# A change to a kernel

A Trainium2 kernel in Tile. Each change is traced through the code before it is run; then its result is given, and at the end why.

## The inputs

From the reference program:

~~~python
D_MODEL = 1024
BATCH = 1
SEQ = 256
DEPTH = 1
GRID_W = 64
CTX_LEN = 256
EPS = 1e-6
POS_BASE = 10000.0
N_MOD = 6
GLA_HEADS = 4
GLA_DK = 64
GLA_DV = 128
GLA_RANK = 16
GLA_GATE_NORM = 16.0
GLA_CHUNK = 64
GLA_QK_W = GLA_HEADS * GLA_DK
GLA_V_W = GLA_HEADS * GLA_DV
HY_WIDTH = D_MODEL - GLA_V_W
HY_ORDER = 2
HY_BANDS = 16
HY_EMB = 2 * HY_BANDS + 1
HY_HIDDEN = 64
HY_SHORT = 3
HY_MIN_DECAY = math.log(1e-2) / 1.5
HY_MAX_DECAY = math.log(1e-2) / 0.3
HY_FILTER_SCALE = 0.02
PROJ_SPLITS = (GLA_QK_W, 2 * GLA_QK_W, 2 * GLA_QK_W + GLA_V_W, 2 * GLA_QK_W + 2 * GLA_V_W,
               2 * GLA_QK_W + 2 * GLA_V_W + GLA_RANK, 2 * GLA_QK_W + 2 * GLA_V_W + 2 * GLA_RANK)
D_IN = 2 * GLA_QK_W + 2 * GLA_V_W + 2 * GLA_RANK + (HY_ORDER + 1) * HY_WIDTH
N_EXPERTS = 16
EC_FACTOR = 2
D_EXPERT = 1024
DEPTH_2 = 2
HEAD_DIM = 64
MLA_HEADS = 8
MLA_Q_RANK = 256
MLA_KV_RANK = 128
MLA_NOPE = 64
MLA_ROPE = 32
MLA_V = 64
DSA_HEADS = 4
IDX_HEADS = 8
IDX_DIM = 32
DIL_HEADS = 4
def setup_inputs(seed=0):
    out = dict(first_inputs(seed))
    for name, value in second_inputs(seed + 1).items():
        if name != "x":
            out[name + "_2"] = value
    return out
def setup_inputs(seed=0):
    import zlib
    import numpy as np
    out = dict(_drawn_inputs(seed))
    spreads = {}
    factors = {'c_ctx': 3.165,
     'norm_mix_g': 3.926,
     'gla_ba_f': 4.954,
     'gla_ba_b': 5.014,
     'gla_norm_g': 6.502,
     'hy_conv_b': 3.17,
     'hy_freq': 5.948,
     'norm_ffn_g': 4.985,
     'mla_q_norm_2': 8.0,
     'mla_kv_norm_2': 6.723,
     'router_group_b_2': 8.0,
     'router_expert_b_2': 8.0}
    for name, (base, spread) in spreads.items():
        noise = np.random.default_rng([zlib.crc32(name.encode()), seed]).standard_normal(out[name].shape)
        drawn = base * np.exp(spread * noise) if base else spread * noise
        out[name] = jnp.asarray(drawn.astype(out[name].dtype))
    for name, factor in factors.items():
        out[name] = (out[name] * factor).astype(out[name].dtype)
    return out
~~~

## The kernel

This version passes the check below. Parts that the changes do not touch are left out, as marked.

~~~python
import math
from contextlib import ExitStack, contextmanager, nullcontext
from collections import deque
from itertools import chain, cycle
import numpy as np
import concourse.bass as bass
import concourse.bacc as bacc
import concourse.tile as tile
from concourse import mybir
from concourse.bass_utils import run_bass_kernel_spmd
from concourse.masks import make_identity
F32 = mybir.dt.float32
BF = mybir.dt.bfloat16
# ... lines 14 to 20 left out
D = 1024
NRING = 3
NR = 9
NX = 4
RB1 = 9
RB2 = 7
ORDERED = {getattr(mybir.EngineType, e) for e in ("PE", "DVE", "Activation", "Pool")}
# ... lines 28 to 37 stand in the diff
ALPHA = (2.0 * 2) ** 0.25
TWO_PI = 2.0 * math.pi
C1 = 6.28125
C2 = float(np.float32(TWO_PI - C1))
DIL = (1, 4, 16)
ROOMS = (("HTh HTl", 2048), ("m2", 1024), ("lae", 512), ("modc dcy", 32), ("sc", 16), ("sel", 4),
# ... lines 44 to 59 left out
VEC2_OFF = {n: 16 * i for i, (n, _) in enumerate(VEC2_ROWS)}
def run(*gens, ratio=1):
    gens = list(gens)
    while gens:
        for i, g in enumerate(list(gens)):
            for _ in range(1 if i == 0 and len(gens) > 1 else ratio):
# ... lines 66 to 70 left out
def mix(a, b, n):
    i = 0
    for _ in a:
# ... lines 74 to 77 left out
def shape_constants():
# ... lines 79 to 115 left out
    mats = [Lf, Lf - Lf[:, reff], Lb, Lb - Lb[:, refb],
            (same & (s > tt)) * g, (same & (s < tt)) * g,
            (s > tt) * g, (s < tt) * g, np.full((128, 128), g),
            (s <= tt) * 1.0, np.ones((128, 128))]
# ... lines 120 to 129 left out
    c["masks"] = np.stack(ms, 0).reshape(4, 2, 128, 256).transpose(2, 0, 1, 3).reshape(128, 2048).astype(mybir.dt.np(BF))
# ... lines 131 to 133 left out
    sel = np.zeros((128, 2, 2), f)
    for nb in range(2):
        for base in (0, 64):
            for i in range(2):
                sel[base + 32 * nb + i, nb, i] = 1.0
    c["sel"] = sel.reshape(128, 4)
# ... lines 140 to 146 left out
class K:
    def __init__(self, ctx, tc, A, dbg=None):
# ... lines 149 to 153 left out
        for i in range(NR):
# ... lines 155 to 161 left out
    def room(self, i, shape, dt=F32, name="room"):
        if i == XT2:
            return self.b2.tile(shape, dt, name=name, tag="xT2")
        return (self.ring if i < NR else self.ring2 if i < NR + NX else self.ringb).tile(shape, dt, name=name, tag=f"w{i}")
# ... lines 166 to 176 left out
    def ps(self, name="ps", b=None, hold=False):
        while b is None or b in self.held:
# ... lines 179 to 183 left out
    def free(self, pt):
        self.held = {b: t for b, t in self.held.items() if t is not pt}
    def slot(self):
        self.rc = (self.rc + 1) % NRING
        return self.room(self.rc, [128, 2048], name="w")
# ... lines 189 to 200 left out
    def fetch(self, *where):
        for t in where:
            if isinstance(t, int):
                self.turn.append(t)
            self.where.append(t)
            self.fetch_one()
    def fetch_one(self):
# ... lines 208 to 210 left out
        while not self.where:
            t = self.turn.pop(0)
# ... lines 213 to 219 left out
    def next_w(self):
        if not self.ahead:
            self.fetch_one()
        return self.ahead.popleft()
    def split(self, hi, lo, src, scale=None, eng=None):
        nc = self.nc
        if scale is None:
            nc.scalar.activation(hi, src, AF.Copy)
            (eng or nc.vector).tensor_tensor(lo, src, hi.bitcast(F32), ALU.subtract)
        else:
            nc.scalar.activation(hi, src, AF.Copy, scale=scale)
            nc.vector.scalar_tensor_tensor(lo, src, scale, hi.bitcast(F32), op0=ALU.mult, op1=ALU.subtract)
# ... lines 232 to 242 left out
    def w_rows(self, *rows, room=None):
        t = self.slot() if room is None else room
# ... lines 245 to 250 left out
    def copy(self, out, in_, scale=None):
        self.flip ^= 1
        if self.flip:
            if scale is None:
# ... lines 255 to 257 left out
        else:
            self.nc.scalar.activation(out, in_, AF.Copy, scale=1.0 if scale is None else scale)
    def mm(self, out, lhsT, rhs, start=True, stop=True):
        self.nc.tensor.matmul(out, lhsT, rhs, start=start, stop=stop)
# ... lines 262 to 264 left out
    def rsq(self, v, scale, eps, name):
        y = self.small(list(v.shape), name + "y", dt=I32)
        for _ in self.rsq_steps(y, v, scale, eps, name):
            pass
        return y.bitcast(F32)
    def rsq_steps(self, y, v, scale, eps, name):
# ... lines 271 to 280 left out
        yield
        nc.vector.tensor_scalar(y, b, -1, 0x5f3759df - 2 ** 31, op0=ALU.mult, op1=ALU.add)
        yield
        y = y.bitcast(F32)
# ... lines 285 to 296 stand in the diff
                                              ap=[[0, 128], [1, n]]))
    def consts(self):
        nc, cp = self.nc, self.cp
        self.z6 = self.room(6, [128, 1664], name="mats")
        self.warm = self.m1.tile([128, 512], BF, name="warm")
        nc.vector.memset(self.warm, 0.0)
        pt = self.m1.tile([1, 1], F32, name="sin0")
        nc.scalar.activation(pt, self.warm[0:1, 0:1], AF.Sin)
# ... lines 305 to 310 left out
    def keep_warm(self, n, b=None):
        if not n:
            return
        pt = self.ps("warm", b)
        for _ in range(n):
            self.mm(pt, self.warm[:, 0:128], self.warm)
# ... lines 317 to 322 left out
    def consts_late(self):
        nc, A, cp = self.nc, self.A, self.cp
        self.identb = cp.tile([128, 128], BF, name="identb")
# ... lines 326 to 340 left out
    def mods_load(self):
# ... lines 342 to 347 left out
        self.sel = p.tile([128, 4], F32, name="sel")
        nc.gpsimd.dma_start(self.sel, A["k_sel"])
# ... lines 350 to 357 left out
    def mods(self, m, cols, room):
# ... lines 359 to 361 left out
        for kp in range(4):
            src = self.A["w_ada"][0, kp * 256:(kp + 1) * 256, m * D:(m + 1) * D].rearrange("(k p) c -> p k c", p=128)
            if room[kp] is None:
# ... lines 365 to 378 left out
        for nb in range(2):
# ... lines 380 to 384 left out
        for k in range(8):
            self.mm(pt[:, 2 * k:2 * k + 2], row[:, (k % 4) * 128:(k % 4 + 1) * 128],
                    self.sel[:, 2 * (k // 4):2 * (k // 4) + 2])
        nc.vector.tensor_copy(cols, pt[:, :16].rearrange("p (k i) -> p k i", i=2))
        yield
    def mods_x(self, mods, tags, ahead=()):
        nc, p, A = self.nc, self.m1, self.A
        accs, ahead = {}, deque(ahead)
        def load(m, kp):
            src = A["w_ada"][0, kp * 256:(kp + 1) * 256, m * D:(m + 1) * D].rearrange("(k p) c -> p k c", p=128)
            if not tags:
                w = self.w(src, [128, 2, D])
                if ahead:
                    self.fetch(*ahead.popleft())
# ... lines 399 to 402 left out
        def add(m, kp, out, wt):
            if kp == 0:
                accs[m] = p.tile([128, D], F32, name="modacc", tag=("idft", "modacc")[m % 2])
            acc = accs[m]
            for kk in range(2):
                c = self.siluc[:, 2 * kp + kk:2 * kp + kk + 1]
                if kp == kk == 0:
                    nc.vector.tensor_scalar(acc, wt[:, kk, :], c, None, op0=ALU.mult)
                else:
                    nc.vector.scalar_tensor_tensor(acc, wt[:, kk, :], c, acc, op0=ALU.mult, op1=ALU.add)
        def end(m, out):
            acc = accs[m]
            if out.shape[1] == 8:
                pt = self.ps("modt")
                for k in range(8):
                    self.mm(pt[:, k:k + 1], acc[:, k * 128:(k + 1) * 128], self.ones[:, 0:1])
                nc.vector.tensor_add(out.rearrange("p (n j) -> p n j", n=2), pt[:, :8].rearrange("p (n j) -> p n j", n=2),
                                     self.badaT[:, 2 * m:2 * m + 2])
            else:
                for nb in range(2):
                    r = 2 * m + nb
                    pt = self.ps("modb")
                    cs = slice(nb * 512, (nb + 1) * 512)
                    nc.vector.scalar_tensor_tensor(acc[0:12, cs], self.bada, self.ident[0:12, r:r + 1], acc[0:12, cs],
                                                   op0=ALU.mult, op1=ALU.add)
                    self.mm(pt, self.ones, acc[:, cs])
# ... lines 429 to 532 left out
    def mixer1(self):
# ... lines 534 to 537 left out
                m1.tile([128, n], F32, name="room", tag=tag)
# ... lines 539 to 542 left out
        room = [m1.tile([128, 2, D], F32, name="wmod", tag=t) for t in ("HTh", "Q8", "HTl")]
        room.append(self.room(4, [128, 2, D], name="wmod"))
        room = [[r[:, j] for j in range(2)] for r in room]
        room0 = [self.hip.tile([128, D], F32, name="wmod", tag="wl", bufs=3) for _ in range(3)]
        room0 += [m1.tile([128, D], F32, name="wmod", tag=t) for t in ("m2", "idft")]
        with self.tc.manual_schedule(engines={mybir.EngineType.PE}):
# ... lines 549 to 571 left out
            def stats():
                nc.gpsimd.tensor_add(x[:, 0], x[:, 0], pos[0])
                for nb in range(2):
                    cs = slice(nb * 512, (nb + 1) * 512)
# ... lines 576 to 645 left out
        def cols(pts):
# ... lines 647 to 653 left out
            def low(k0, wl):
                for k in range(2):
                    for c, i, pt in pts:
                        self.mm(pt, wl[:, k, c * 128:(c + 1) * 128], hTh[i][:, k0 + k], start=False,
                                stop=(k0 + k == 7))
                yield
            return high, low
        def toks(acc, tiles):
# ... lines 662 to 668 left out
            def low(k0, wl):
                for k in range(2):
                    for i in tiles:
                        ts = slice(i % 2 * 128, (i % 2 + 1) * 128)
                        self.mm(acc[i], hTh[i // 2][:, k0 + k, ts], wl[:, k], start=False, stop=(k0 + k == 7))
                yield
# ... lines 675 to 893 left out
        def gla_out(sct):
# ... lines 895 to 906 left out
            def outs(t):
                po = [self.ps("o") for _ in range(2)]
# ... lines 909 to 929 left out
            def transposed(t):
# ... lines 931 to 933 left out
                ts = slice(t * 128, (t + 1) * 128)
# ... lines 935 to 951 left out
        mats = self.z6[:, 0:1152].rearrange("p (m c) -> p m c", m=9)
        nc.sync.dma_start(mats, A["k_mats"][:, 0:1152].rearrange("p (m c) -> p m c", m=9))
        both = self.cp.tile([128, 2, 128], F32, name="tri")
# ... lines 955 to 960 stand in the diff
        nc.sync.dma_start(gm, A["k_glamask"].rearrange("p (a b) -> p a b", a=2))
        nc.sync.dma_start(wr, A["w_router"].rearrange("p (k e) -> p k e", k=8))
        wa = m1.tile([33, 512], F32, name="wa", tag="lae")
# ... lines 964 to 984 left out
        self.fetch(7, 3, 8)
# ... lines 986 to 1000 left out
        def w_out_hy():
            for k in (4, 5, 6, 7):
                wh, wl = self.halves(wo[k // 2][:, k % 2])
                for part in range(2):
                    for t in range(2):
                        ts = slice(t * 128, (t + 1) * 128)
                        for nb in range(2):
                            if k == 4 and part == 0:
                                po[t, nb] = self.ps("wo", 2 + 2 * t + nb)
                            cs = slice(nb * 512, (nb + 1) * 512)
                            if part == 0:
                                self.mm(po[t, nb], yTh[:, k, ts], wh[:, cs], start=(k == 4), stop=False)
                                self.mm(po[t, nb], yTl[:, k, ts], wh[:, cs], start=False, stop=False)
                            else:
                                self.mm(po[t, nb], yTh[:, k, ts], wl[:, cs], start=False, stop=False)
                        yield
        def w_out_gla():
# ... lines 1018 to 1023 left out
            def end(t, nb, ss):
                ts, cs, pt = slice(t * 128, (t + 1) * 128), slice(nb * 512, (nb + 1) * 512), po[t, nb]
                for k in range(4):
                    self.mm3(pt, (yTh[:, k, ts], yTl[:, k, ts]), [a[:, cs] for a in w[k]], start=False, stop=(k == 3))
                tm = m1.tile([128, 512], F32, name="wot", tag=("lae", "aT")[nb])
                nc.vector.tensor_mul(tm, pt, m2[:, cs])
                nc.vector.tensor_add(x[:, t, cs], x[:, t, cs], tm)
                nc.scalar.activation(tm, x[:, t, cs], AF.Square, accum_out=ss)
# ... lines 1032 to 1040 left out
        for k in range(8):
            self.mm(pt[:, 0:16], self.ones, wrb[:, k, 0:16], start=(k == 0), stop=(k == 7))
# ... lines 1043 to 1100 left out
    def moe1(self, order):
# ... lines 1102 to 1105 left out
            q.tile([128, 2048], F32, name="room", tag=tag)
        xh = self.b2.tile([128, 2, D], F32R, name="xh1", tag="y2")
        xl = self.b2.tile([128, 2, D], F32R, name="xl1", tag="xT2")
# ... lines 1109 to 1116 left out
        for t in range(2):
            tm = xr[:, t]
            r = self.rs[t].bitcast(F32)
            nc.scalar.activation(xh[:, t], x[:, t], AF.Copy, scale=r)
            nc.scalar.activation(tm, x[:, t], AF.Copy, scale=r)
            nc.gpsimd.tensor_tensor(xl[:, t], tm, xh[:, t].bitcast(F32), ALU.subtract)
# ... lines 1123 to 1130 left out
            nc.vector.match_replace(wk, m8, src, -1.0)
            src = wk
        self.keep_warm(W3)
# ... lines 1134 to 1145 stand in the diff
        xsTs, Gs, Ss = {}, {}, {}
        def gather(gg):
            S = q.tile([128, 2, 8, 32], F32R, name="S1", tag="y1")
            for t in range(2):
                nc.vector.tensor_tensor(S[:, t], self.iota[:, None, 32:64].to_broadcast([128, 8, 32]),
                                        key[:, t, 8 * gg:8 * gg + 8, None].to_broadcast([128, 8, 32]), ALU.is_equal)
            xsT = q.tile([128, 8, 256], F32, name="xsT1", tag="xsT1")
            Ss[gg] = S.rearrange("p t e c -> p t (e c)").bitcast(F32)
            for i in range(2):
                xsTs[2 * gg + i] = xsT[:, :, i * 128:(i + 1) * 128]
            Sv = S.rearrange("p t e c -> p t (e c)")
            for b in range(4):
                pt = self.ps("ga")
                for j in range(2):
                    k = 2 * b + j
                    for i, (src, t) in enumerate(((xh, 0), (xl, 0), (xh, 1), (xl, 1))):
                        self.mm(pt[:, j * 256:(j + 1) * 256], src[:, t, k * 128:(k + 1) * 128], Sv[:, t],
                                start=(i == 0), stop=(i == 3))
                for j in range(2):
                    k = 2 * b + j
                    if j:
                        nc.vector.tensor_scalar(xsT[:, k, :], pt[:, j * 256:(j + 1) * 256], self.scf[:, k:k + 1],
                                                self.mcf[:, 0, k:k + 1], op0=ALU.mult, op1=ALU.add)
                    else:
                        nc.scalar.activation(xsT[:, k, :], pt[:, j * 256:(j + 1) * 256], AF.Identity,
                                             scale=self.scf[:, k:k + 1], bias=self.mcf[:, 0, k:k + 1])
                yield
# ... lines 1173 to 1189 left out
        extra = [q.tile([128, 2048], F32, name="wx", tag=t) for t in ("dilf", "hh1")]
        self.ssx = self.sm.tile([128, 2, 2], F32, name="ssx")
        self.fetch(*range(NR, NR + 5), (self.rc + 1) % NRING, NR + 5, (self.rc + 2) % NRING, self.rc, *range(NR + 6, NR + RB1), *extra)
        first = gather(0)
        for _ in range(2):
            next(first)
        order.__exit__(None, None, None)
        for g in range(4):
# ... lines 1198 to 1200 left out
            pg = [self.ps("pg") for _ in range(2)]
            pu = [self.ps("pu") for _ in range(2)]
            for kp in range(4):
                for pp in (pg, pu):
                    wt = [self.next_w() for _ in range(4)]
                    for kk in range(2):
                        k = 2 * kp + kk
                        for nb in range(2):
                            for e in range(4):
                                self.mm(pp[nb][32 * e:32 * e + 32, :], xsT[:, k, e * 32:(e + 1) * 32],
# ... lines 1211 to 1226 left out
            if g == 1:
                run(gather(1))
                onehot(1)
            py = [self.ps("py") for _ in range(2)]
            for kp in range(4):
                wt = [self.next_w() for _ in range(4)]
# ... lines 1233 to 1239 left out
            for nb in range(2):
                cs = slice(nb * 512, (nb + 1) * 512)
                nc.vector.scalar_tensor_tensor(y[:, cs], py[nb], Gs[g][1], m5[:, cs], op0=ALU.mult, op1=ALU.mult)
# ... lines 1243 to 1254 left out
        room = self.z6[:, 1408:1608]
# ... lines 1256 to 1316 left out
    def mixer2(self, l, xtok, gain, bias, factors, rs, tok, o, p):
# ... lines 1318 to 1359 left out
        def proj(c0, c1):
            for c in range(c0, c1, 512):
                n = min(512, c1 - c)
                pts = [self.ps("pj2", hold=True) for _ in range(2)]
                def low(wl, k0, m, n, pts, c):
                    for t in range(2):
                        for k in range(m):
                            self.mm(pts[t][:, :n], xTh[:, k0 + k, t * 128:(t + 1) * 128], wl[:, k, :], start=False,
                                    stop=(k0 + k == 7))
                        if k0 + m == 8:
                            put(pts, c, n, t)
                    yield
# ... lines 1372 to 1477 left out
        def dsa_index():
# ... lines 1479 to 1494 left out
            for t in (1, 0):
# ... lines 1496 to 1498 left out
                acc = accs[t]
# ... lines 1500 to 1509 left out
        def dsa_top():
            for t in (1, 0):
                n = nk[t]
                acc = accs[t]
# ... lines 1514 to 1641 left out
        def w_o_first():
            for k in range(6):
# ... lines 1644 to 1646 left out
                for part in range(2):
                    for t in range(2):
                        ts = slice(t * 128, (t + 1) * 128)
                        for nb in range(2):
                            cs = slice(nb * 512, (nb + 1) * 512)
                            if part == 0:
                                self.mm(pts[t, nb], oTh[:, k, ts], wh[:, cs], start=(k == 0), stop=False)
                                self.mm(pts[t, nb], oTl[:, k, ts], wh[:, cs], start=False, stop=False)
                                yield
                            else:
                                self.mm(pts[t, nb], oTh[:, k, ts], wl[:, cs], start=False, stop=False)
# ... lines 1658 to 1677 left out
        self.fetch(8, 7)
# ... lines 1679 to 1697 left out
    def transposed(self, src, dst, scale, bias, parts):
        nc = self.nc
        def evac(pt, b, ts, eng):
            for j in range(4):
                k = 4 * b + j
                pv, sc = pt[:, j * 128:(j + 1) * 128], scale[:, k:k + 1]
                bi = None if bias is None else bias[:, k:k + 1]
                if eng == nc.vector:
                    eng.tensor_scalar(dst[:, k, ts], pv, sc, bi, op0=ALU.mult, **({} if bias is None else dict(op1=ALU.add)))
                else:
                    eng.activation(parts[0][:, k, ts], pv, AF.Copy if bias is None else AF.Identity, scale=sc,
                                   **({} if bias is None else dict(bias=bi)))
        tss = [slice(t * 128, (t + 1) * 128) for t in range(2)]
        for b in range(2):
            pts = [self.ps("xT") for _ in range(2)]
# ... lines 1713 to 1718 left out
            ks = slice(4 * b, 4 * b + 4)
            for t, eng in ((1, nc.gpsimd), (0, nc.vector)):
                eng.tensor_tensor(parts[1][:, ks, tss[t]], dst[:, ks, tss[t]], parts[0][:, ks, tss[t]].bitcast(F32),
                                  ALU.subtract)
    def route2_logits(self, l, s, y, sT, lg, o_trans, end):
# ... lines 1724 to 1739 left out
        def steps(g, n):
            for _ in range(n):
# ... lines 1742 to 1779 left out
        for t, (r, mean, _) in enumerate(norms):
            nc.vector.scalar_tensor_tensor(lg[:, t], self.rc1[:, l], mean, pls[t][:, 0:40], op0=ALU.mult, op1=ALU.add)
            nc.vector.scalar_tensor_tensor(lg[:, t], lg[:, t], r, self.rb[:, l], op0=ALU.mult, op1=ALU.add)
        return norms
    def route2(self, s, q, y, xh, xl, lg, norms):
        nc = self.nc
# ... lines 1786 to 1795 stand in the diff
            nc.vector.max(m8[:, t], lg[:, t, 0:8])
        for t in range(2):
            nc.vector.max_index(i8[:, t], m8[:, t], lg[:, t, 0:8])
        cold = q.tile([128, 2, 4], F32, name="cold")
        nc.vector.tensor_tensor(cold, self.iota[:, None, 0:4].to_broadcast([128, 2, 4]),
                                i8[:, :, 0:1].to_broadcast([128, 2, 4]), ALU.not_equal)
        nc.vector.scalar_tensor_tensor(le.rearrange("p t (g e) -> p t g e", g=4),
# ... lines 1803 to 1806 left out
        for t in range(2):
            nc.vector.max(m2[:, t], le[:, t])
        for t in range(2):
            nc.vector.max_index(i2[:, t], m2[:, t], le[:, t])
        oh = q.tile([128, 2, 2, 32], F32, name="oh")
# ... lines 1812 to 1824 stand in the diff
        count, room_ = le[:, 0], le[:, 1]
        nc.vector.tensor_copy(count, pp[:, 64:96])
# ... lines 1827 to 1833 stand in the diff
                js = slice(i, i + n // 2)
                tm = q.tile([128, n // 2, n], F32, name="picked")
                nc.vector.tensor_tensor(tm, perm[:, js], src[:, None, :].to_broadcast([128, n // 2, n]), ALU.mult)
                nc.vector.tensor_reduce(out[:, js], tm, axis=AX.X, op=ALU.add)
        def order():
            sc = q.tile([128, 32], F32, name="score")
            nc.vector.scalar_tensor_tensor(sc, count, 32.0, self.iota[:, 0:32], op0=ALU.mult, op1=ALU.subtract)
            for i in range(0, n, n // 2):
                js = slice(i, i + n // 2)
                tm = q.tile([128, n // 2, n], F32, name="picked")
                nc.vector.tensor_tensor(tm, sc[:, None, NS:].to_broadcast([128, n // 2, n]),
                                        sc[:, NS:][:, js, None].to_broadcast([128, n // 2, n]), ALU.is_gt)
                nc.vector.tensor_reduce(rank[:, js], tm, axis=AX.X, op=ALU.add)
            nc.vector.tensor_tensor(perm, self.iota[:, 0:n, None].to_broadcast([128, n, n]),
                                    rank[:, None, :].to_broadcast([128, n, n]), ALU.is_equal)
            idf = q.tile([128, 32], F32, name="score")[:, 0:n]
            pick(idf, self.iota[:, NS:32])
            nc.vector.tensor_copy(ids, idf)
            for t in range(2):
                pick(keyd[:, t], key[:, t, NS:])
        def gates():
            e4 = q.tile([128, 2, 4], F32, name="e4")
            nc.vector.tensor_tensor(e4, lg[:, :, 0:4], m8[:, :, 0:1].to_broadcast([128, 2, 4]), ALU.subtract)
# ... lines 1857 to 1861 left out
            nc.vector.tensor_tensor(w[:, 0], m2[:, :, 1], m2[:, :, 0], ALU.subtract)
# ... lines 1863 to 1867 left out
            for j in range(2):
                nc.vector.tensor_tensor(oh[:, :, j], oh[:, :, j], w[:, 2 + j, :, None].to_broadcast([128, 2, 32]), ALU.mult)
            nc.vector.tensor_add(gate, oh[:, :, 0], oh[:, :, 1])
            for t in range(2):
                pick(gated[:, t], gate[:, t, NS:])
            nc.vector.memset(room_[:, 0:NS], float(BIG))
            nc.vector.tensor_scalar(room_[:, NS:], rank, NB - 0.5, float(BIG - SMALL), op0=ALU.is_lt, op1=ALU.mult)
            nc.vector.tensor_scalar(room_[:, NS:], room_[:, NS:], float(SMALL), None, op0=ALU.add)
            cm = q.tile([128, 1 + ROUNDS], F32, name="cm")
            over = q.tile([128, 32], F32, name="score")
            nc.vector.tensor_tensor(over, count, room_, ALU.subtract)
            nc.vector.tensor_reduce(cm[:, 0:1], over, axis=AX.X, op=ALU.max)
            for j in range(ROUNDS):
                nc.vector.tensor_scalar(cm[:, 1 + j:2 + j], cm[:, 0:1], j * BIG + 0.5, None, op0=ALU.is_gt)
            nc.vector.tensor_reduce(cm[:, 0:1], cm[:, 1:], axis=AX.X, op=ALU.add)
            nc.vector.tensor_copy(nr, cm[:, 0:1])
# ... lines 1884 to 1889 stand in the diff
        return r
    def loads2(self, l, groups, ids=None):
        nc, A = self.nc, self.A
        named = {}
        def expert(i):
            if i < NS or ids is None:
                return i
            if i not in named:
                c = i - NS
                _, vs = nc.values_load_multi_w_load_instructions(
                    ids()[0:1, c:c + 4], [mybir.EngineType.SP], min_val=NS, max_val=31,
                    skip_runtime_bounds_check_because="they are a permutation of NS to 31, worked out from ranks that differ")
# ... lines 1902 to 1913 left out
            return d_[l, bass.ds(e, 1)].rearrange("o p (k c) -> p (o k) c", k=2)
        def gu(g):
            return [(lambda i=i, h=h: gu_src(i, h), [128, 4, 512]) for h in range(2) for i in groups[g][1]]
        def d(g):
            return [(lambda i=i: d_src(i), [128, 2, D]) for i in groups[g][1]]
        n = len(groups)
        return gu(0) + [a for g in range(1, n) for a in gu(g) + d(g - 1)] + d(n - 1)
    def moe2_round(self, l, q, groups, r, xh, xl, acc, g_col, b_col, residual=None, extra=None, order=None):
        nc, A = self.nc, self.A
        further = groups is FURTHER
        keys = (lambda t, i, m: r.all_keys[:, t, i:i + m]) if further else r.keys
        gate = (lambda t, i: r.all_gates[:, t, i:i + 1]) if further else r.gate
        xsTs, Ss, Gs = {}, {}, {}
        last = len(groups) - 1
        def gather(g0, then=None):
            gs = range(g0, min(g0 + 3, last + 1))
            m = 128 * len(gs)
            S = self.cp.tile([128, 2, 384], F32R, name="S2", tag="gb")
            xsT = q.tile([128, 8, 384], F32, name="xsT2", tag="xsT2")
            for t in range(2):
                g = g0
                while g in gs:
                    n, places = groups[g]
                    e = g
                    while e in gs and groups[e][0] == n and (further or (groups[e][1][0] < NS) == (places[0] < NS)):
                        e += 1
                    k = (e - g) * 128 // n
                    Sv = S[:, t, (g - g0) * 128:(e - g0) * 128].rearrange("p (e c) -> p e c", c=n)
                    nc.vector.tensor_tensor(Sv, self.iota[:, None, 32:32 + n].to_broadcast([128, k, n]),
                                            keys(t, places[0], k)[:, :, None].to_broadcast([128, k, n]), ALU.is_equal)
                    g = e
            for g in gs:
                c = slice((g - g0) * 128, (g - g0 + 1) * 128)
                Ss[g], xsTs[g] = S[:, :, c], xsT[:, :, c]
            if then:
                then()
            for k in range(8):
                pt = self.ps("ga2")[:, :m]
                for i, (src, t) in enumerate(((xh, 0), (xl, 0), (xh, 1), (xl, 1))):
                    self.mm(pt, src[:, t, k * 128:(k + 1) * 128], S[:, t, :m], start=(i == 0), stop=(i == 3))
                if k % 2:
                    nc.vector.tensor_scalar(xsT[:, k, :m], pt, g_col[:, k:k + 1], b_col[:, k:k + 1],
                                            op0=ALU.mult, op1=ALU.add)
                else:
                    nc.scalar.activation(xsT[:, k, :m], pt, AF.Identity, scale=g_col[:, k:k + 1],
                                         bias=b_col[:, k:k + 1])
        def onehot(g):
            n, places = groups[g]
            S = Ss.pop(g).bitcast(F32)
# ... lines 1963 to 1969 left out
            for j, i in enumerate(places):
                c = slice(n * j, n * j + n)
                for t in range(2):
                    self.mm(pt[c, 0:1], S[:, t, c], gate(t, i), start=(t == 0), stop=(t == 1))
            nc.vector.tensor_copy(gs, pt[:, 0:1])
            Gs[g] = (G, gs)
        hids, ys = {}, {}
        def gate_up(g):
            n, places = groups[g]
            xsT = xsTs.pop(g)
            pg = self.ps("pg2")
            for h in range(2):
                wt = [self.next_w() for _ in places]
                for k in range(4 * h, 4 * h + 4):
                    for j, w in enumerate(wt):
                        c = slice(n * j, n * j + n)
                        self.mm(pg[c, :], xsT[:, k, c], w[:, k % 4, :], start=(k == 0), stop=(k == 7))
            hid = hids[g] = q.tile([128, 256], F32, name="hid2", tag="hid2", bufs=2)
            nc.scalar.activation(hid, pg[:, 0:256], AF.Silu)
            nc.vector.tensor_mul(hid, hid, pg[:, 256:512])
        def hid_transposed(g):
            hid = hids.pop(g)
# ... lines 1992 to 1994 left out
            hidT = q.tile([128, 2, 128], F32, name="hidT2", tag="hidT2")
            nc.vector.tensor_copy(hidT, pt[:, 0:256].rearrange("p (f s) -> p f s", f=2))
            return hidT
        def down(g, hidT):
            n, places = groups[g]
            gs = Gs[g][1]
            wd = [self.next_w() for _ in places]
            yhl = q.tile([128, 2, D], F32R, name="yhl2", tag="yhl2", bufs=2)
            yh, yl = yhl[:, 0], yhl[:, 1]
            for nb in range(2):
                py = self.ps("py2")
                for f in range(2):
                    for j, w in enumerate(wd):
                        c = slice(n * j, n * j + n)
                        self.mm(py[c, :], hidT[:, f, c], w[:, f, nb * 512:(nb + 1) * 512], start=(f == 0), stop=(f == 1))
                c = slice(nb * 512, (nb + 1) * 512)
                nc.scalar.activation(yh[:, c], py, AF.Copy, scale=gs)
                nc.vector.scalar_tensor_tensor(yl[:, c], py, gs, yh[:, c].bitcast(F32), op0=ALU.mult, op1=ALU.subtract)
            ys[g] = (yh, yl)
        def scatter(g):
            G = Gs.pop(g)[0]
            yh, yl = ys.pop(g)
            for t in range(2):
                for nb in range(2):
                    pt = self.ps("sct2")
                    c = slice(nb * 512, (nb + 1) * 512)
                    Gv = G[:, t * 128:(t + 1) * 128]
                    self.mm(pt, Gv, yh[:, c], start=True, stop=False)
                    self.mm(pt, Gv, yl[:, c], start=False, stop=True)
                    nc.vector.tensor_add(acc[:, t, c], acc[:, t, c], pt)
        if residual:
            a, b, c = [(self.rc + i) % NRING for i in range(3)]
            self.fetch(b, NR + NX, c, *range(NR + NX + 1, NR + RB2), extra[0], a, XT2, extra[1])
# ... lines 2028 to 2035 stand in the diff
        gate_up(0)
        if residual:
            r.order()
            r.gates()
        onehot(0)
        if residual:
            next(residual)
        for g in range(last + 1):
            if g < last:
# ... lines 2045 to 2050 left out
            if g % 3 == 1 and g + 2 <= last:
                gather(g + 2)
# ... lines 2053 to 2069 left out
    def room2(self):
        if self.b2 is None:
            self.b2 = self.ctx.enter_context(self.tc.tile_pool(name="b2", bufs=1, reuse_waits="tile"))
            self.b2.tile([128, 2, D], F32, name="room", tag="y2")
            self.ring2 = self.ctx.enter_context(self.tc.tile_pool(name="ring2", bufs=1, reuse_waits="tile"))
            for i in range(NR, NR + NX):
                self.room(i, [128, 2048])
        return nullcontext()
    def block2(self, out):
# ... lines 2079 to 2087 left out
        for l in range(2):
# ... lines 2089 to 2112 left out
                norms = self.route2_logits(l, x, y, sT, lg, *ends)
                self.banks(range(8))
            with self.more_ring(RB2), tc.tile_pool(name=f"me{l}", bufs=1, reuse_waits="tile") as q:
                extra = [q.tile([128, 2048], F32, name="wx", tag="yhl2", bufs=2) for _ in range(2)]
# ... lines 2117 to 2123 stand in the diff
                    for nb in range(2):
                        cs = slice(nb * 512, (nb + 1) * 512)
                        r = q.tile([128, 2, 512], F32, name="gb2")
                        for i in range(2):
# ... lines 2128 to 2130 left out
                        for t in range(2):
                            ys = y[:, t, cs]
                            nc.vector.scalar_tensor_tensor(ys, ys, ALPHA, r[:, 0], op0=ALU.mult, op1=ALU.mult)
                            nc.vector.scalar_tensor_tensor(ys, r[:, 1], ALPHA, ys, op0=ALU.mult, op1=ALU.add)
                    yield
                res = residual()
                next(res)
                r = self.routes = self.route2(x, q, y, xh, xl, lg, norms)
                self.moe2_round(l, q, GROUPS, r, xh, xl, y, vc("ln1_g_2"), vc("ln1_b_2"), res, extra, order)
# ... lines 2140 to 2143 left out
                with tc.If(rv > 0):
                    key = r.all_keys
                    nc.vector.tensor_tensor(key, key, r.room[:, None, :].to_broadcast([128, 2, 32]), ALU.subtract)
                    nc.vector.tensor_scalar(key, key, float(BIG), None, op0=ALU.add)
                    with tc.For_i(0, rv, 1):
                        nc.vector.tensor_scalar(key, key, -float(BIG), None, op0=ALU.add)
                        self.moe2_round(l, q, FURTHER, r, xh, xl, y, vc("ln1_g_2"), vc("ln1_b_2"))
# ... lines 2151 to 2155 left out
            if l == 0:
                for cs in (slice(0, 512), slice(512, D)):
                    nc.scalar.activation(x[:, 0, cs], y[:, 0, cs], AF.Identity, scale=st[0][1], bias=nm)
                    nc.vector.tensor_scalar(x[:, 1, cs], y[:, 1, cs], st[1][0], st[1][1], op0=ALU.subtract, op1=ALU.mult)
# ... lines 2160 to 2163 left out
        nc.vector.scalar_tensor_tensor(x[:, 1], y[:, 1], st[1][0], gb[:, 0], op0=ALU.subtract, op1=ALU.mult)
        nc.vector.scalar_tensor_tensor(x[:, 1], x[:, 1], st[1][1], gb[:, 1], op0=ALU.mult, op1=ALU.add)
        nc.sync.dma_start(outv[:, 1], x[:, 1])
        for nb in range(2):
            cs = slice(nb * 512, (nb + 1) * 512)
            nc.vector.tensor_mul(x[:, 0, cs], x[:, 0, cs], gb[:, 0, cs])
            (nc.vector if nb else nc.gpsimd).tensor_add(x[:, 0, cs], x[:, 0, cs], gb[:, 1, cs])
            nc.sync.dma_start(outv[:, 0, cs], x[:, 0, cs])
# ... lines 2172 to 2181 left out
def layout(inputs):
# ... lines 2183 to 2185 left out
    def blocks(w, cuts):
        w = np.asarray(w).reshape(8, 128, -1).transpose(1, 0, 2)
        return np.concatenate([w[:, :, a:b].reshape(128, -1) for a, b in zip(cuts, cuts[1:])], axis=1)
    allin["w_in"] = blocks(inputs["w_in"][0], (0, 512, 1024, 1536, 1568, 2080, 2592, 3104))
    allin["w_in_2"] = np.stack([blocks(w, (0, 512, 1024, 1096, 1608, 2120, 2632, 3144, 3400)) for w in inputs["w_in_2"]])
    gu = [np.asarray(inputs[n]).reshape(2, 32, 2, 4, 128, 256) for n in ("expert_w_gate_2", "expert_w_up_2")]
    allin["expert_w_gate_up_2"] = np.stack(gu, axis=5).transpose(0, 1, 2, 4, 3, 5, 6).reshape(2, 32, 2, 128, 2048)
# ... lines 2193 to 2199 left out
    allin["vecs_2"] = np.concatenate([np.asarray(inputs[n]).reshape(16, 128) for n, _ in VEC2_ROWS])
# ... lines 2201 to 2230 left out
~~~

## The check

Each version is built for the chip and then run in the instruction-level simulator with its race detector on. The run must end, and the outputs must be finite and agree with the reference within bounds. A version can fail by a data race, a semaphore race, a deadlock, NaN or inf, wrong values, a read of memory that it has not written, or a refusal by the build. The simulator fills memory that was never written with NaN and refuses most reads of bytes that still belong to an earlier tile. Tile gives a tile its slot at its first write; tiles of one tag take their slots in the order in which the code first writes them, while other ready work may be reordered; a deadlock over slots is found when the kernel is built. The race detector takes semaphore waits and drains, with what follows from them, as order. Queue order serves between TensorE's matmuls and transposes, except in the row-tile case below; on another engine it does not order a compute instruction's write after an earlier compute instruction's read, whatever the distance. It also counts as data races, when nothing orders them, two engines on one PSUM bank and 32-partition quadrant, reads included; two matmuls from different row tiles of one tiling mode into one bank and quadrant; and two Pool instructions in which different Q7 cores both read or both write the same 16 partitions, the cores being counted from each operand's start partition. A wait on an engine's compute instruction covers its earlier compute instructions. Most reads of SBUF or PSUM bytes last written under another tensor's name are refused, padding included.

## Change 1, to the kernel above

~~~diff
--- before.py
+++ after.py
@@ -28,10 +28,10 @@
 XT2 = -1
 W1, W3, W4, W5, W6, V1, V2, V3 = 9, 16, 12, 4, 5, 2, 3, 2
 AHEAD = {7: (10,), 10: (3,), 11: (4, 9), 12: (11, 12), 13: (5, 6)}
-NS, NB, BIG, SMALL = 8, 4, 64, 32
+NS, NB, BIG, SMALL = 6, 6, 64, 32
 PAIRS = [(BIG, (i, i + 1)) for i in range(0, NS + NB, 2)]
 QUADS = [(SMALL, tuple(range(i, i + 4))) for i in range(NS + NB, 32, 4)]
-GROUPS = PAIRS[:4] + [QUADS[0], PAIRS[4], QUADS[1], PAIRS[5]] + QUADS[2:]
+GROUPS = PAIRS[:3] + [g for two in zip(QUADS, PAIRS[3:]) for g in two] + QUADS[3:]
 FURTHER = [(BIG, (i, i + 1)) for i in range(0, 32, 2)]
 A1, A2, A3 = 24, 8, 6
 ROUNDS = -(-(256 - SMALL) // BIG)
@@ -285,12 +285,14 @@
         z = self.small(sh, name + "z")
         for c2 in (1.0, 4.0, 256.0):
             if sh[-1] == 1:
-                nc.vector.scalar_tensor_tensor(z, y, t, y, op0=ALU.mult, op1=ALU.mult)
+                nc.vector.tensor_scalar(z, y, t, y, op0=ALU.mult, op1=ALU.mult)
+                yield
+                nc.vector.tensor_scalar(y, z, -3.0 * c2, y, op0=ALU.add, op1=ALU.mult)
             else:
                 nc.vector.tensor_mul(z, y, y)
                 nc.vector.tensor_mul(z, z, t)
-            yield
-            nc.vector.scalar_tensor_tensor(y, z, -3.0 * c2, y, op0=ALU.add, op1=ALU.mult)
+                yield
+                nc.vector.scalar_tensor_tensor(y, z, -3.0 * c2, y, op0=ALU.add, op1=ALU.mult)
             yield
     def bcast_row(self, dst, row_dram, n, eng=None):
         (eng or self.nc.gpsimd).dma_start(dst, bass.AP(tensor=row_dram.tensor, offset=row_dram.offset,
@@ -955,6 +957,7 @@
         nc.sync.dma_start(both, A["k_mats"][:, 1152:1408].rearrange("p (m c) -> p m c", m=2))
         self.tri, self.ones = both[:, 0], both[:, 1]
         self.warm = both.rearrange("p a b -> p (a b)").bitcast(BF)
+        self.trib, self.onesb = self.warm[:, 1:256:2], self.warm[:, 257:512:2]
         self.iota = self.cp.tile([128, 96], F32, name="iota")
         nc.sync.dma_start(self.iota, A["k_iota"])
         gm = m1.tile([128, 2, 128], U32, name="glam")
@@ -1134,12 +1137,12 @@
         pt = self.ps("sel")
         for t in range(2):
             self.tr(pt[:, t * 16:(t + 1) * 16], wk[:, t * 128:(t + 1) * 128])
-        sel = q.tile([128, 2, 16], F32, name="sel1")
+        sel = q.tile([128, 2, 16], BF, name="sel1")
         nc.vector.tensor_scalar(sel, pt[:, 0:32].rearrange("p (t e) -> p t e", t=2), 0.0, None, op0=ALU.is_lt)
         pp = self.ps("pos")
-        self.mm(pp[:, 0:16], self.tri, sel[:, 0, :])
-        self.mm(pp[:, 16:32], self.ones, sel[:, 0, :], start=True, stop=False)
-        self.mm(pp[:, 16:32], self.tri, sel[:, 1, :], start=False, stop=True)
+        self.mm(pp[:, 0:16], self.trib, sel[:, 0, :])
+        self.mm(pp[:, 16:32], self.onesb, sel[:, 0, :], start=True, stop=False)
+        self.mm(pp[:, 16:32], self.trib, sel[:, 1, :], start=False, stop=True)
         self.keep_warm(W5)
         key = q.tile([128, 2, 16], F32, name="key1")
         nc.vector.tensor_mul(key, sel, pp[:, 0:32].rearrange("p (t e) -> p t e", t=2))
@@ -1786,10 +1789,13 @@
         for t, (r, _, nm) in enumerate(norms):
             nc.scalar.activation(xh[:, t], s[:, t], AF.Identity, scale=r, bias=nm)
         nc.scalar.activation(y[:, 1], s[:, 1], AF.Identity, scale=r, bias=nm)
-        nc.gpsimd.tensor_tensor(xl[:, 0], y[:, 0], xh[:, 0].bitcast(F32), ALU.subtract)
-        nc.gpsimd.tensor_tensor(xl[:, 1, 0:512], y[:, 1, 0:512], xh[:, 1, 0:512].bitcast(F32), ALU.subtract)
+        def low(nb):
+            for t in range(2):
+                cs = slice(nb * 512, (nb + 1) * 512)
+                nc.vector.tensor_tensor(xl[:, t, cs], y[:, t, cs], xh[:, t, cs].bitcast(F32), ALU.subtract)
         room = self.cp.tile([128, 4, 2, 32], F32, name="routes", tag="wr")
-        le, sel, key, gate = [room[:, i] for i in range(4)]
+        le, free, key, gate = [room[:, i] for i in range(4)]
+        sel = free.rearrange("p t e -> p (t e)")[:, 0:32].bitcast(BF).rearrange("p (t e) -> p t e", t=2)
         m8 = q.tile([128, 2, 8], F32, name="rm8")
         i8 = q.tile([128, 2, 8], U32, name="ri8")
         for t in range(2):
@@ -1812,13 +1818,14 @@
         nc.vector.tensor_tensor(oh, self.iota[:, None, None, 0:32].to_broadcast([128, 2, 2, 32]),
                                 i2[:, :, 0:2, None].to_broadcast([128, 2, 2, 32]), ALU.is_equal)
         nc.vector.tensor_add(sel, oh[:, :, 0], oh[:, :, 1])
+        low(0)
         self.keep_warm(W4)
         pp = self.ps("pos2")
-        self.mm(pp[:, 0:32], self.tri, sel[:, 0, :])
-        self.mm(pp[:, 32:64], self.ones, sel[:, 0, :], start=True, stop=False)
-        self.mm(pp[:, 32:64], self.tri, sel[:, 1, :], start=False, stop=True)
-        self.mm(pp[:, 64:96], self.ones, sel[:, 0, :], start=True, stop=False)
-        self.mm(pp[:, 64:96], self.ones, sel[:, 1, :], start=False, stop=True)
+        self.mm(pp[:, 0:32], self.trib, sel[:, 0, :])
+        self.mm(pp[:, 32:64], self.onesb, sel[:, 0, :], start=True, stop=False)
+        self.mm(pp[:, 32:64], self.trib, sel[:, 1, :], start=False, stop=True)
+        self.mm(pp[:, 64:96], self.onesb, sel[:, 0, :], start=True, stop=False)
+        self.mm(pp[:, 64:96], self.onesb, sel[:, 1, :], start=False, stop=True)
         self.keep_warm(W6)
         nc.vector.tensor_mul(key, sel, pp[:, 0:64].rearrange("p (t e) -> p t e", t=2))
         nr = q.tile([128, 1], I32, name="nrounds")
@@ -1827,7 +1834,7 @@
         n = 32 - NS
         rank = q.tile([128, n], F32, name="rank")
         perm = q.tile([128, n, n], BF, name="perm")
-        keyd, gated = [q.tile([128, 2, n], F32, name=f"byrank{i}") for i in range(2)]
+        keyd, gated = free.rearrange("p t e -> p (t e)")[:, 0:2 * n].rearrange("p (t e) -> p t e", t=2), oh[:, :, 0, 0:n]
         ids = q.tile([128, n], I32, name="ids")
         def pick(out, src):
             for i in range(0, n, n // 2):
@@ -1884,6 +1891,7 @@
         class Routes:
             pass
         r = Routes()
+        r.low = lambda: low(1)
         r.order, r.gates, r.ids, r.rounds, r.all_keys, r.all_gates, r.room = order, gates, ids, nr, key, gate, room_
         r.keys = lambda t, i, m: key[:, t, i:i + m] if i < NS else keyd[:, t, i - NS:i - NS + m]
         r.gate = lambda t, i: gate[:, t, i:i + 1] if i < NS else gated[:, t, i - NS:i - NS + 1]
@@ -2028,8 +2036,7 @@
         else:
             self.plan(self.loads2(l, groups), 0)
             self.turn = [*range(NRING, NR + RB2), XT2]
-        gather(0, residual and (lambda: nc.vector.tensor_tensor(
-            xl[:, 1, 512:], acc[:, 1, 512:], xh[:, 1, 512:].bitcast(F32), ALU.subtract)))
+        gather(0, residual and r.low)
         if residual:
             next(residual)
             order.__exit__(None, None, None)
@@ -2117,7 +2124,7 @@
                 xh = q.tile([128, 2, D], F32R, name="xh")
                 xl = self.cp.tile([128, 2, D], F32R, name="xl", tag="x")
                 for tag, n, bufs in (("xsT2", 8 * 384, 1), ("G2", 256, 3), ("hid2", 256, 2), ("hidT2", 256, 1), ("oh", 128, 1),
-                                     ("perm", 288, 1), ("picked", 288, 1)):
+                                     ("perm", 338, 1), ("picked", 338, 1)):
                     q.tile([128, n], F32, name="room", tag=tag, bufs=bufs)
                 gb = [A["ln1_g_2"][l], A["ln1_b_2"][l]]
                 def residual():
~~~

### Trace

1. Hunks in order.
- Constants: NS 8→6, NB 4→6, new GROUPS order.
- `rsq_steps`: for width 1, `scalar_tensor_tensor` becomes `tensor_scalar` with y as pointer scalar.
- mixer1: `trib` and `onesb`, stride-2 bf16 views of `both`.
- moe1: `sel1` becomes BF, and its three matmuls take bf16 operands.
- route2: `xl` is computed by `low(nb)` on VectorE in column halves; `sel` becomes a BF view of `free`.
- route2 matmuls go to bf16, and `low(0)` is inserted.
- `keyd` now lies on `free` and `gated` on `oh`.
- `r.low` is passed as `then` of `gather(0)`.
- Room sizes `perm` and `picked` go from 288 to 338.

2. Groups. PAIRS has range(0,12,2), six pairs. QUADS has range(12,32,4), five quads. GROUPS = P0 P1 P2, Q0 P3 Q1 P4 Q2 P5, Q3 Q4: 11 groups, 32 places, each once. Before there were also 11. Gathers start at 0, 3, 6 and 9. Trip 0 merges P0..P2: k = 3·128/64 = 6, `key[:, t, 0:6]`, all static. Trip 3 has three separate runs (Q0 k=4, P3 k=2, Q1 k=4). The last merges Q3 and Q4: k=8, places 24..31, contiguous, and m=256. The keyd index for place 31 is 25, within n=26. The capacity rule agrees: `rank < NB - 0.5` gives BIG to ranks 0..5, places 6..11, which are the pairs; the rest are quads of 32.

3. Named experts. `c = i - NS`, reading `c:c+4`. Q0 reads 6:10, P3 reads 0:4 (places 6..9), Q1 10:14, P4 is covered, Q2 14:18, P5 (place 10) 4:8, Q3 18:22, Q4 22:26. The largest end is 26 = n. P5's read also covers places 12 and 13, already named, with the same values. The code that stores them is left out; a second naming gives the same expert. `min_val=NS` = 6 matches ids, picked from `iota[:, 6:32]`.

4. Are dynamic loads emitted before `ids` is written? `r.order()` stands after `gate_up(0)`. Static loads ahead of the first named one are now gu(0) 4 + gu(1) 4 + d(0) 2 + gu(2) 4 + d(1) 2 = 16; formerly gu(3) and d(2) added 6, giving 22. At the round's start `self.fetch(b, 13, c, 14, 15, extra[0], a, XT2, extra[1])` issues 9. `self.fetch(8, 7)` earlier issues 2, making 11. AHEAD lists eight further slots; if all of those were expert loads, the count would be 19, and loads 17 to 19 would read `ids` before `order()` writes it. Where AHEAD is used, what the plan holds first, and the body of `fetch_one` are left out. With 11 from printed calls the 16 suffice. This place stays the main risk, undecided by the printed lines.

5. `rsq_steps`. `tensor_scalar(z, y, t, y, mult, mult)` gives y·t·y, as before. The second gives (z − 3c2)·y. Pointer scalars must share a dtype, as the Trainium skill says under scalar operands; y is the F32 bitcast, and t was already a pointer scalar beside it. A scalar just written by VectorE would be stale without a semaphore; Tile tracks that read-after-write and waits. The output y coincides with its own [P,1] scalar, one element per partition, read before it is written. The yields number two per trip on both branches.

6. bf16 views. An fp32 word's high half is the odd bf16 element, so `warm[:, 1:256:2]` has 128 elements, tri's high halves, and `257:512:2` has 128 of ones. The matrices are `(s <= tt) * 1.0` and ones, at indices 9 and 10, where 1152 = 9·128. 1.0 is 0x3F800000, so its high half is exactly 1.0 in bf16. Start addresses are multiples of 2 bytes. Stationary and moving are both BF, and PSUM accumulates in fp32, so counts up to 256 are exact. `self.warm` is the same `both` tile, so the name and its DMA write are covered.

7. `sel` as BF. In moe1 it holds 0/1 from `is_lt`; `tensor_mul(key, sel, pp)` mixes BF SBUF with fp32 PSUM, one PSUM input, which VectorE converts. It is not a reduction, so no low-precision accumulation is involved. In route2, 32 F32 words make 64 BF = [2,32], fully written by `tensor_add` before the matmuls.

8. `keyd` over `sel`. `free` has 64 words per partition and keyd takes 52. Its first write is `pick(keyd[:, t], ...)` in `order()`, after the five matmuls and the `key` product that read sel; Tile orders that write after the reads in one tile. Each pick covers js 0:13 and 13:26, so all 52 words are written before `r.keys` reads them for groups 3 onward. Trip 0's gather uses `key`. Closed.

9. `gated` over `oh`. `oh[:, :, 0, 0:26]` is written after `tensor_add(gate, oh[:,:,0], oh[:,:,1])`, its last read, and pick's source is `gate`, not oh. `gates()` is emitted before `onehot(0)`. FURTHER uses `all_gates`, so nothing else needs these bytes.

10. `xl`. `low(0)` writes columns 0:512 of both t, `low(1)` the rest, both before gather's matmuls: `then()` stands ahead of `for k in range(8)`. Does residual change y first? The first `next(res)` precedes route2, which itself writes `y[:, 1]`, so it cannot have scaled y yet; the next `next(residual)` follows `gather(0)`. y is intact. xl shares tag "x" and is now first written later, after the activations reading `s`. Those are on ScalarE and wait for nothing behind `low(0)`, so no slot cycle shows. The removed Pool instructions carried only these writes. `residual and r.low` is None in further rounds, when xl is complete.

11. Space. perm is 26·26·2 = 1352 bytes and picked 13·26·4 = 1352, both 338 words, matching the rooms. Growth is about 200 bytes each plus 8 for rank and for ids, against 384 freed by the two byrank tiles. The total cannot be formed.

12. Weighing. Arithmetic, overlays, dtypes and orderings close on printed lines. The riskiest new access is the earlier SP read of `ids`, with 16 static loads against 11 visible prefetches; `r.order()` writes ids right after `gate_up(0)`. No certain failure was found, so the forecast is a pass, with a read of unwritten `ids` as the alternative.

Verdict before the run: it passes the check (chance of passing: 62 in 100).

### Result

The version read memory that it had not written, or went out of bounds.

~~~text
RuntimeError: Attempt to read data for sbuf tensor ids_5737 (id: 748) accessed memory that's uninitialized
~~~

## Trying a fix

Step 4 found it: `ids_5737` is the tile that `r.order()` fills, and loads 17 to 19 read it first. Only `a`, `XT2` and `extra[1]` carry those loads; with the loads in this order their fetches must follow `r.order()`, since loads 17 to 19 are not static.

~~~diff
--- before.py
+++ after.py
@@ -2033,5 +2033,5 @@
         if residual:
             a, b, c = [(self.rc + i) % NRING for i in range(3)]
-            self.fetch(b, NR + NX, c, *range(NR + NX + 1, NR + RB2), extra[0], a, XT2, extra[1])
+            self.fetch(b, NR + NX, c, *range(NR + NX + 1, NR + RB2), extra[0])
         else:
             self.plan(self.loads2(l, groups), 0)
@@ -2044,4 +2044,5 @@
         if residual:
             r.order()
+            self.fetch(a, XT2, extra[1])
             r.gates()
         onehot(0)
~~~

Ten earlier slots plus six make 16 loads, all static; the other three follow the write of `ids`, so Tile can order the register reads after it. Slot order and the two `yhl2` tiles keep their sequence, and `gate_up(0)` takes only four loaded weights. The count of ten rests partly on `AHEAD` and left-out callers; one more early expert load would repeat the fault. A second fault in the regrouping could also have been hidden, but a pass is likelier. Chance of passing: 80 in 100.

The patched version passed the check.

The run confirms that a fetch of `a`, `XT2` and `extra[1]` after `r.order()` removes the early read; the patched version was not run on a chip. The patch cures the fault, giving up the early issue of three loads. That exactly these three carry loads 17 to 19 was a guess at left-out lines, and a pass shows only that deferring them suffices. Calling `r.order()` before the round's own `self.fetch` might be another cure; it was not tried.

## Why change 1 failed

The rule comes from the message and the code: a read emitted ahead of the only write has nothing to wait for. What protected these lines before was the length of the static list ahead of the first named load: with `NS = 8` it had 22 loads, so every prefetch up to the write of the index had a fixed expert. A chip would be harmed (not run): SP would take an arbitrary expert index, with the runtime bounds check skipped.

The trace in hindsight. Step 4 reached the right place and the right figures, and even named the loads at risk. It went wrong in "With 11 from printed calls the 16 suffice", which assumed that the eight `AHEAD` slots carried something else.

The printed code spoke against that. `AHEAD` with `fetch(8, 7)` names each of slots 3 to 12 once. The round's own call names the three ring slots, 13 to 15, both `extra` tiles and `XT2`. That is 19 different buffers, each named once: the pattern of one weight prefetch filling every free buffer. The old 22 covered 19, while the new 16 did not. The pass of the patched version fits that count.

Step 12 then closed on "No certain failure was found". The patched version showed no second fault.

To carry over. When a change cuts the number of loads whose addresses are known early, count every prefetch slot named before the index is written and compare it with the new static count, including slots filled by earlier phases.
